# A change to a kernel

A Trainium2 kernel in Tile. Each change is traced through the code before it is run; then its result is given, and at the end why.

## The inputs

From the reference program:

~~~python
D_MODEL = 2048
BATCH = 1
SEQ = 512
DEPTH = 1
DEC_BATCH = 8
DEC_SEQ = 1
PAST_LEN = 256
PAGE_SIZE = 128
M_HEADS = 4
M_DK = 128
M_DV = 256
F_HEADS = 8
F_DH = 128
D_FF = 5632
CONV_W = 3
CHUNK = 128
Q_BLOCK = 128
NORM_EPS = 1e-6
M_QK = M_HEADS * M_DK
M_V = M_HEADS * M_DV
F_W = F_HEADS * F_DH
SPLIT_SIZES = (M_QK, M_QK, M_V, M_V, M_HEADS, M_HEADS, F_W, F_W, F_W, F_HEADS, D_MODEL, D_MODEL)
SPLIT_POINTS = tuple(sum(SPLIT_SIZES[:i + 1]) for i in range(len(SPLIT_SIZES) - 1))
P_IN = sum(SPLIT_SIZES)
IDX_M_FORGET = 5
IDX_F_FORGET = 9
kernel_name = 'hybrid_mlstm_fox_convffn_adaln_step'
~~~

The reference program's inputs, by name, type and shape:

~~~text
x_prompt: float32 [1, 512, 2048]
x_sample: float32 [8, 1, 2048]
c_prompt: float32 [1, 2048]
c_sample: float32 [8, 2048]
cache_k: float32 [1, 20, 128, 8, 128]
cache_v: float32 [1, 20, 128, 8, 128]
cache_logf: float32 [1, 20, 128, 8]
page_table: int32 [8, 2]
state_C: float32 [1, 8, 4, 256, 128]
state_n: float32 [1, 8, 4, 128]
state_m: float32 [1, 8, 4]
state_conv: float32 [1, 8, 2, 5632]
w_ada: float32 [1, 2048, 12288]
b_ada: float32 [1, 12288]
norm1_w: float32 [1, 2048]
w_in: float32 [1, 2048, 10256]
b_in: float32 [1, 10256]
m_hnorm_w: float32 [1, 1024]
f_qnorm_w: float32 [1, 128]
f_knorm_w: float32 [1, 128]
w_proj_a: float32 [1, 1024, 2048]
w_proj_b: float32 [1, 1024, 2048]
w_out: float32 [1, 2048, 2048]
norm2_w: float32 [1, 2048]
w_ffn_in: float32 [1, 2048, 11264]
conv_w: float32 [1, 3, 5632]
conv_b: float32 [1, 5632]
w_ffn_out: float32 [1, 5632, 2048]
~~~

## The kernel

This version passes the check below. Parts that the changes do not touch are left out, as marked.

~~~python
from contextlib import ExitStack
import numpy as np
import concourse.bass as bass
import concourse.tile as tile
from concourse import mybir
from concourse._compat import with_exitstack
from concourse.masks import make_identity
F32 = mybir.dt.float32
F32R = mybir.dt.float32r
BF16 = mybir.dt.bfloat16
I32 = mybir.dt.int32
AF = mybir.ActivationFunctionType
# ... lines 13 to 23 left out
FH = 8
# ... lines 25 to 51 left out
def tile_hybrid_step(ctx: ExitStack, tc: tile.TileContext, I, O):
# ... lines 53 to 56 left out
    wp = ctx.enter_context(tc.tile_pool(name="wp", bufs=3))
    hp = ctx.enter_context(tc.tile_pool(name="hp", bufs=2 * KC))
    sp = ctx.enter_context(tc.tile_pool(name="sp", bufs=33))
    tp = ctx.enter_context(tc.tile_pool(name="tp", bufs=4))
    pa = ctx.enter_context(tc.tile_pool(name="pa", bufs=2, space=bass.MemoryType.PSUM))
    pm = ctx.enter_context(tc.tile_pool(name="pm", bufs=4, space=bass.MemoryType.PSUM))
# ... lines 63 to 71 left out
    def st(name, dt=F32):
        return sp.tile([P, 528], dt, tag="s", name=nm(name))
    def pt(name, dt=F32):
        return sp.tile([P, 528], dt, tag="p", name=nm(name), bufs=9)
# ... lines 76 to 78 left out
        return pm.tile([P, 512], F32, tag="mm", name=nm(name))
# ... lines 80 to 120 left out
    sel = mconst([P, FH], "sel", F32R)
    V.tensor_tensor(sel, ident[:, :FH], ident[:, 32:32 + FH], op=ALU.add)
    def raw_tile():
        return wp.tile([P, 1024], F32, tag="raw", name=nm("raw"), bufs=7)
    def wraw(src):
        raw = raw_tile()
# ... lines 127 to 129 left out
    def wtwo(raw, n=1024):
# ... lines 131 to 134 left out
    def wsplit(src, raw=None):
# ... lines 136 to 153 left out
    def dense(src, xs, name, raw=None):
# ... lines 155 to 490 left out
    raw = raws.pop(0)[0]
# ... lines 492 to 578 left out
        def put(j, f, *a):
            todo[j].append(on(f, *a))
# ... lines 581 to 711 left out
    lfg = mconst([P, NS * NPG, FH], "lfg")
# ... lines 713 to 744 left out
    lfx = mconst([FH, NS], "lfx")
# ... lines 746 to 755 left out
    def g_cumsum():
# ... lines 757 to 769 left out
        mm, m = cm[cur][:MH, :SEQ], cm[1 - cur][:MH, :SEQ]
# ... lines 771 to 777 left out
        nf = st("nf")[:FH, :SEQ]
        S.mul(nf, psf[32:40, :], -1.0)
        R["nF"] = rows_r(nf, FH)
# ... lines 781 to 798 left out
        for hh in range(MH):
# ... lines 800 to 818 left out
        hh = H.i
# ... lines 820 to 826 left out
        H.masks = nmb, dg
    def m_decay(H):
        hh = H.i
        nmb, dg = H.masks
        H.masks = None
        H.we = tiny("we")
        S.activation(H.we[:, :NB], aT[:, :, hh], AF.Exp, bias=nmb[:, SEQ - 1:SEQ])
        H.dts = []
# ... lines 835 to 862 left out
        H.pr = tiny("pr")
# ... lines 864 to 866 left out
        hh = H.i
# ... lines 868 to 870 left out
        H.ssc = ssc = tiny("ssc")
        H.sden = sden = tiny("sden")
# ... lines 873 to 899 left out
        hh = H.i
        Db, Ib = scb[:, hh, 0], scb[:, hh, 1]
        dv = tiny("dv")
        H.cq = cq = tiny("cq")
# ... lines 904 to 933 left out
        H.rd = rd = st("rd")
# ... lines 935 to 956 left out
        H.kt = st("kt")
# ... lines 958 to 966 left out
        H.kt = H.vt = None
# ... lines 968 to 970 left out
        for e in range(2):
            t = H.hm[e][:, SEQ:N]
            V.tensor_tensor(cq[:, e * NS:(e + 1) * NS], cq[:, e * NS:(e + 1) * NS], Ib, op=ALU.mult)
            V.tensor_tensor(t, H.v[e][:, SEQ:N], ssc[:, :NS], op=ALU.mult)
            V.tensor_tensor(t, t, cq[:, e * NS:(e + 1) * NS], op=ALU.add)
            V.tensor_tensor(t, t, sden[:, :NS], op=ALU.mult)
        sq = [pt("sq") for _ in range(2)]
        for e in range(2):
            S.activation(sq[e][:, :N], H.hm[e][:, :N], AF.Square)
        V.tensor_tensor(sq[0][:, :N], sq[0][:, :N], sq[1][:, :N], op=ALU.add)
        H.sq = parts_r(sq[0], V)
    def m_out(H, follows):
        between = [on(m_masks, follows), on(m_decay, follows)] if follows else ()
        r = rsqrt(sums_r(H.sq), 1.0 / 256, add=H.rd, between=between)
        H.rd = None
        for e in range(2):
            t = H.hm[e]
            V.tensor_tensor(t[:, :N], t[:, :N], r[:, :N], op=ALU.mult)
            V.scalar_tensor_tensor(t[:, :N], t[:, :N], col(C_HN + H.i * 2 + e), H.o[e][:, :N],
                                   op0=ALU.mult, op1=ALU.mult)
            ya.append(split(sp, "s", t, "ya"))
        if H.i == MH - 1:
            G.dma_start(O["ns"], nso)
    def three(ps, w, x, first, last):
        for i, (a, b) in enumerate(((w[0], x[0]), (w[0], x[1]), (w[1], x[0]))):
            T.matmul(ps, a, b, start=(first and i == 0), stop=(last and i == 2))
    pending += ada_steps(G1)
    calls[:] = 0, 1, 3
    mheads = [Head() for _ in range(MH)]
    for hh, H in enumerate(mheads):
        H.i, H.vt, H.hm, H.v, H.o = hh, [], [], [], []
        H.q = m_proj("q")
        H.k = m_proj("k")
        if hh == 0:
            bg += [on(m_masks, H), on(m_decay, H)]
        else:
            bg += [None, None]
        bg += [on(m_rows, H), None, None, None]
        for j in range(NB):
            bg += [on(m_scores, H, j), None]
        bg += [on(m_dots, H)]
        H.v = [m_proj("v"), m_proj("v")]
        bg += [None, on(m_values, H, 0), on(m_values, H, 1), on(m_states, H), None, on(m_den, H), None, on(m_bound, H),
               on(m_keys, H), None, None, None, on(m_num, H, 0), None, on(m_num, H, 1), None, on(m_state, H)]
        H.o = [m_proj("o"), m_proj("o")]
        follows = mheads[hh + 1] if hh + 1 < MH else None
        bg += [None] * 9 + [on(m_tokens, H)] + [None] * 6 + [on(m_out, H, follows)]
    H = mheads = follows = None
    dmg = dram([KC, P, N], "dmg")
    def w_gate(j, which):
        i = 1 + 24 + 24 + which * KC + j
        acc = dense(I["w_in"][i], h, "gate")
        sg = st("sgm")
        S.activation(z2(sg), acc, AF.Sigmoid, bias=col(C_BIN + i - 1))
        return sg
    assert not pending
    pending += ada_steps(SC2)
    calls[:] = 0, 1, 2
    sgs = []
    while bg:
        sgs.append(w_gate(len(sgs), 0))
    NG = len(sgs)
    hX = {n: [None] * 8 for n in range(1, 8)}
    for i in range(8):
        (ah, al), (bh, bl) = h[i], h[8 + i]
        hX[1][i], hX[2][i], hX[3][i] = (ah[:, :HN], al[:, :HN]), (bh[:, :HN], bl[:, :HN]), (bh[:, HN:N], bl[:, HN:N])
    dxf = dp.tile([16, P, 528], F32R, tag="dxf", name="dxf")
    def h_sums(i):
        u = [pt("hu") for _ in range(2)]
        for t, c in zip(u, (i, 8 + i)):
            V.tensor_tensor(t[:, :N], h[c][0][:, :N].bitcast(F32), h[c][1][:, :N].bitcast(F32), op=ALU.add)
        b11, b12, b21, b22 = (t[:, o:o + HN] for t in u for o in (0, HN))
        V.tensor_tensor(b11, b11, b12, op=ALU.subtract)
        V.tensor_tensor(b12, b22, b12, op=ALU.subtract)
        V.scalar_tensor_tensor(b22, b22, -1.0, b11, op0=ALU.mult, op1=ALU.subtract)
        V.scalar_tensor_tensor(b21, b22, -1.0, b21, op0=ALU.mult, op1=ALU.subtract)
        for n, f in ((5, b11), (6, b22), (7, b12), (4, b21)):
            t = st("hf", F32R) if n in (5, 6) else pt("hf", F32R)
            hX[n][i] = hi, lo = parts_of(t)
            S.copy(hi, f)
# ... lines 1051 to 1057 stand in the diff
        def __init__(self, gates):
            self.gates = gates
            super().__init__([I["w_in"][49 + g] for g in gates], hX, ORDER)
        def temp(self, name):
            return pt(name)
        def c11(self):
            V.tensor_tensor(self.tt[:, :HN], self.z, self.tt[:, :HN], op=ALU.add)
        def c12(self):
            V.tensor_tensor(self.tg[:, :HN], self.y, self.tg[:, :HN], op=ALU.add)
        def c22(self):
            V.tensor_tensor(self.tt[:, HN:N], self.x, self.tt[:, HN:N], op=ALU.add)
        def out(self, e):
            g = self.gates[e]
            parts = (self.tt[:, :HN], self.tg[:, :HN]) if e == 0 else (self.tg[:, HN:N], self.tt[:, HN:N])
            for z, t in enumerate(parts):
                o = slice(z * HN, (z + 1) * HN)
                if g < KC:
                    V.tensor_tensor(t, t, self.pa[e][:, o], op=ALU.mult)
                G.dma_start((dmg[g] if g < KC else dsg[g - KC])[:, o], t)
        def after(self, r):
            if r > 10:
                return
            b = [col(C_BIN + 48 + g) for g in self.gates]
            if r == 7:
                S.activation(self.tg[:, HN:N], self.x, AF.Sigmoid, bias=b[1], scale=-1.0)
                self.pa = []
                for g in self.gates:
                    self.pa.append(pt("pao") if g < KC else None)
                    if g < KC:
                        nc.sync.dma_start(self.pa[-1][:, :N], dmg[g])
            if r == 8:
                S.activation(self.tt[:, HN:N], self.tt[:, HN:N], AF.Sigmoid, bias=b[1], scale=-1.0)
                S.activation(self.tt[:, :HN], self.tt[:, :HN], AF.Sigmoid, bias=b[0])
                S.activation(self.tg[:, :HN], self.tg[:, :HN], AF.Sigmoid, bias=b[0])
            if r == 9:
                self.out(1)
            if r == 10:
                self.out(0)
                self.__dict__.clear()
    dv = dram([FH, P, N], "dv")
    class ValuePair(GatePair):
        def __init__(self, heads):
            self.heads = heads
            self.chunks = [25 + 3 * hh + 2 for hh in heads]
            Pair.__init__(self, [I["w_in"][i] for i in self.chunks], hX, ORDER)
        def out(self, e):
            hh = self.heads[e]
            parts = (self.tt[:, :HN], self.tg[:, :HN]) if e == 0 else (self.tg[:, HN:N], self.tt[:, HN:N])
            for z, t in enumerate(parts):
                o = slice(z * HN, (z + 1) * HN)
                G.dma_start(dv[hh][:, o], t)
                G.dma_start(O["vT"][:, hh, o], t)
        def after(self, r):
            if r > 10:
                return
            b = [col(C_BIN + i - 1) for i in self.chunks]
            if r == 7:
                S.activation(self.tg[:, HN:N], self.x, AF.Identity, bias=b[1], scale=-1.0)
            if r == 8:
                S.activation(self.tt[:, HN:N], self.tt[:, HN:N], AF.Identity, bias=b[1], scale=-1.0)
                S.activation(self.tt[:, :HN], self.tt[:, :HN], AF.Identity, bias=b[0])
                S.activation(self.tg[:, :HN], self.tg[:, :HN], AF.Identity, bias=b[0])
            if r == 9:
                self.out(1)
            if r == 10:
                self.out(0)
                self.__dict__.clear()
    dqk = dram([2, FH, P, N], "dqk")
    qwc = mconst([P, 1], "qwc")
    V.tensor_scalar(qwc, col(C_QN), -DK ** -0.5, None, op0=ALU.mult)
    nkw = mconst([P, 1], "nkw")
    V.tensor_scalar(nkw, col(C_KN), -1.0, None, op0=ALU.mult)
    mask_m = lt = None
    qkS = mconst([P, 2, 2, NS, 4], "qkS", tag="m2")
    qS, kS = qkS[:, 0], qkS[:, 1]
    class QueryPair(GatePair):
        def __init__(self, hh):
            self.hh = hh
            self.chunks = [25 + 3 * hh, 25 + 3 * hh + 1]
            self.sq, self.parts = {}, {}
# ... lines 1138 to 1180 left out
    def rows_load():
        root["x"], root["r"] = pt("xr"), pt("rb")
        for e in range(2):
            o = slice(e * 64, e * 64 + 64)
            Y.dma_start(root["x"][:, o].rearrange("p (h n) -> p h n", h=FH),
                              dqk[e, :, :, SEQ:N].rearrange("h p n -> p h n"))
            Y.dma_start(root["r"][:, o].rearrange("p (h n) -> p h n", h=FH),
# ... lines 1188 to 1203 left out
    def s_load(i):
# ... lines 1205 to 1208 left out
        W.k[i] = qb, kps
# ... lines 1210 to 1214 left out
    W = Pages()
    W.v, W.k = {}, {}
    sc = mconst([P, NPG, NS, FH], "sc", tag="m1")
    def s_scores(i, part):
        e, b = divmod(i, NS)
        qb, kps = W.k[i]
# ... lines 1221 to 1224 left out
        elif part == 0:
            V.tensor_tensor(kps, kps, qb[:, :512].unsqueeze(1).to_broadcast([P, NPG, 512]), op=ALU.mult)
        else:
            V.tensor_reduce(sc[:, :, b, e * 4:e * 4 + 4], kps.rearrange("p g (h d) -> p g h d", h=4),
                            axis=AX.X, op=ALU.add)
        if part == NPG - 1:
            del W.k[i]
    def run(fs):
        for f in fs:
            f()
    root = {}
    dss, drr = dram([2, FH, N], "dss"), dram([2, FH, N], "drr")
    def f_load(H):
        H.q, H.k, H.rq, H.rk, H.v = (st("fi") for _ in range(5))
        for t, src in ((H.q, dqk[0, H.i]), (H.rq, drr[0, H.i].partition_broadcast(P)), (H.k, dqk[1, H.i]),
                       (H.rk, drr[1, H.i].partition_broadcast(P)), (H.v, dv[H.i])):
            Y.dma_start(t[:, :N], src)
    def f_norm(H):
        for t, w, r in ((H.q, qwc, H.rq), (H.k, nkw, H.rk)):
            V.scalar_tensor_tensor(t[:, :N], t[:, :N], w, r[:, :N], op0=ALU.mult, op1=ALU.mult)
        H.rq = H.rk = None
    def f_keys_out(H):
        Y.dma_start(O["kT"][:, H.i, :], H.k[:, :N])
    heads = []
    for hh in range(FH):
        H = Head()
        H.i, H.p, H.pt, H.fs, H.sm, H.tp = hh, [], {}, {}, {}, {}
        heads.append(H)
    H = None
    gates = list(range(NG, KC + NB2))
    others = [GatePair(gates[2 * i:2 * i + 2]) for i in range(len(gates) // 2)]
    others[1:1] = [ValuePair((2 * i, 2 * i + 1)) for i in range(FH // 2)]
    units = []
    for hh in range(FH):
        units += [QueryPair(hh), others.pop(0)]
    units += others
    late_ada = {}
    def late_load(k):
        late_ada[k] = [wraw(I["w_ada"][k * P:(k + 1) * P, SH2 * DM + e * 1024:SH2 * DM + (e + 1) * 1024])
                       for e in range(2)]
    def late_product(k):
        if k == 0:
            late_ada["ps"] = mm_ps("adp")
        raw = late_ada.pop(k)
        ada_mm(late_ada["ps"], [(k, raw[g // 2][:, g % 2 * 512:(g % 2 + 1) * 512], k == 0, k == KC - 1)
                                for g in range(4)], False)
        if k == KC - 1:
            late_ada["sb"] = ada_out(late_ada.pop("ps"), 4)
    def late_turn():
        ada_store(SH2, late_ada.pop("sb"))
    t0, tq = 7 * (len(units) - 2), 7 * (2 * FH)
    halves = [(j, e) for j in range(NB2, KC) for e in range(2)]
    gw = {}
    def gate_load(n):
        if n < len(halves):
            j, e = halves[n]
            gw[n] = raw_tile()
            Y.dma_start(gw[n], I["w_in"][1 + 24 + 24 + KC + j][:, e * 1024:(e + 1) * 1024])
    def gate_cast(n):
        if n < len(halves):
            raw = gw[n]
            gw[n] = raw, *(wp.tile([P, 1024], F32R, tag=t, name=nm(t)) for t in ("wh", "wl"))
            S.copy(gw[n][1], raw)
    def gate_low(n):
        if n < len(halves):
            raw, wh, wl = gw[n]
            V.tensor_tensor(wl, raw, wh.bitcast(F32), op=ALU.subtract)
            gw[n] = wh, wl
    def gate_split(n):
        gate_cast(n)
        gate_low(n)
    def upper():
        ups = st("ups")
        G.memset(ups[:, :P], 1.0)
        G.affine_select(ups[:, :P], ups[:, :P], pattern=[[-1, P]], compare_op=ALU.is_gt, fill=0.0,
                        base=0, channel_multiplier=1)
        W.ups = ups
    late_steps = {7 * (KC + 2): late_turn, tq + 2: root_load, tq + 5: root_make, tq + 8: rows_load, tq + 11: rows_make,
                  tq + 15: lambda: (s_rows(0), s_rows(1)), t0 + 9: lambda: (hX.pop(5), f_load(heads[0]), upper()),
                  t0 + 8: lambda: (gate_load(0), gate_load(1)),
# ... lines 1305 to 1311 stand in the diff
    late_steps = {t: on(run, f) for t, f in late_steps.items()}
    for k in range(KC):
        late_steps.update({7 * (1 + k) + 3: on(late_load, k), 7 * (1 + k) + 6: on(late_product, k)})
    early = {}
    for j in range(KC):
        if j == KC - 3:
            early = {c: wraw(I["w_pa"][c]) for c in range(j, KC)}
        if j == KC - 2:
            units[0].load((1, 0), (1, 1))
        if j == KC - 1:
            units[0].load((0, 0), (0, 1))
        acc = dense(I["w_pa"][j], ya, "pa", raw=early.pop(j, None))
        if j == KC - 1:
            with tc.high_priority():
                units[0].ahead(-2)
                units[0].ahead(-1)
        if j < NG:
            t = sgs[j]
            V.tensor_tensor(z2(t), acc, z2(t), op=ALU.mult)
        else:
            t = pt("pao")
            S.copy(z2(t), acc)
        G.dma_start(dmg[j], t[:, :N])
        if j % 2 == 0 and j < KC - 2:
            h_sums(j // 2)
        if j == KC - 3:
            h_sums(KC // 2 - 1)
    assert not pending
    ya = sgs = t = None
    T, V, S = (Ordered(tc, e) for e in (T, V, S))
    for n in (7, 4):
        for i in range(8):
            t = st("hf", F32R)
            G.dma_start(t[:, :N], dxf[i + 8 * (n == 4)][:, :N])
            hX[n][i] = parts_of(t)
    run_pairs(units, late_steps, 0)
    hX = units = t = None
    G, Y = (Ordered(tc, e) for e in (G, Y))
    lfd = mconst([FH, NS, FH], "lfd")
    V.tensor_tensor(lfd, lfx.unsqueeze(2).to_broadcast([FH, NS, FH]),
                    ident[:FH, :FH].unsqueeze(1).to_broadcast([FH, NS, FH]), op=ALU.mult)
    lg4 = lfg.rearrange("p (b g) h -> p g b h", g=NPG)
    sbias = mconst([P, NPG, NS, FH], "sbias", tag="m0")
    def s_offsets():
        ups = W.ups
        psb = mm_ps("sbias")
        o0 = psb[:, 0:64].rearrange("p (b h) -> p b h", b=NS)
        o1 = psb[:, 64:128].rearrange("p (b h) -> p b h", b=NS)
        T.matmul(o0, ups[:, :P], lg4[:, 0], start=True, stop=False)
        T.matmul(o0, ones, lg4[:, 1], start=False, stop=False)
        T.matmul(o0, ones[:FH, :], lfd, start=False, stop=True)
        T.matmul(o1, ups[:, :P], lg4[:, 1], start=True, stop=False)
        T.matmul(o1, ones[:FH, :], lfd, start=False, stop=True)
        W.ps = psb
        W.ups = None
    def s_keep():
        V.tensor_copy(sbias, W.ps[:, :128].rearrange("p (g b h) -> p g b h", g=NPG, b=NS))
        W.ps = None
    vS = mconst([P, FH, NS], "vS")
    Y.dma_start(vS, dv[:, :, SEQ:N].rearrange("h p n -> p h n"))
    yf = []
    def highs(src, name, n):
        hi, lo = st(name + "h", F32R), st(name + "l", F32R)
        S.copy(hi[:, :n], src[:, :n])
        return hi, lo
    def lows(parts, src, n):
        hi, lo = parts
        V.tensor_tensor(lo[:, :n], src[:, :n], hi[:, :n].bitcast(F32), op=ALU.subtract)
    def f_split(H):
        H.qr, H.kr = highs(H.q, "fq", SEQ), highs(H.k, "fk", SEQ)
    def f_split_low(H):
        lows(H.qr, H.q, SEQ)
        lows(H.kr, H.k, SEQ)
    def f_values(H):
        H.ps = ps = mm_ps("vtp")
        for j in range(NB):
            T.transpose(ps[:, j * P:(j + 1) * P], H.v[:, j * P:(j + 1) * P], ident)
        H.vt = highs(ps, "fv", 3 * P)
        H.last = st("last")
        S.copy(H.last[:, :P], ps[:, 3 * P:])
        H.v = None
    def f_values_low(H):
        lows(H.vt, H.ps, 3 * P)
        H.ps = None
    def f_forget(H):
        psb = spread(R["nF"], H.i, "nFb")
        H.nf = st("nfb")
# ... lines 1399 to 1405 left out
            three(ps[:, :n], [t[:, i * P:n] for t in H.qr], [t[:, :n] for t in H.kr], True, False)
        T.matmul(ps[:, i * P:n], identb, mask_f, start=False, stop=True)
        H.fs[i] = ps
    def f_max(H, i):
        n = (i + 1) * P
        ps = H.fs.pop(i)
        s = st("fs")
        sm = tiny("sm")
        V.tensor_tensor_reduce(s[:, :n], ps[:, :n], H.nf[:, :n], -1.0, 3e38, ALU.add, ALU.min, sm[:, 0:1])
        S.activation(s[:, :n], s[:, :n], AF.Exp, bias=sm[:, 0:1], scale=-1.0, accum_out=sm[:, 1:2])
        H.p.append(s)
        H.sm[i] = sm
        if i == NB - 1:
            H.q = H.k = H.v = H.qr = H.kr = H.nf = None
    def f_scale(H, i):
        n = (i + 1) * P
        s, sm = H.p[i], H.sm.pop(i)
        V.reciprocal(sm[:, 1:2], sm[:, 1:2])
        V.tensor_scalar(s[:, :n], s[:, :n], sm[:, 1:2], None, op0=ALU.mult)
    def f_turn(H, j):
        w = SEQ - j * P
        ps = mm_ps("fPT")
        for b, c in ((j, 0),) if j != 1 else ((1, 0), (3, w)):
            for i in range(b, NB):
                T.transpose(ps[:, c + (i - b) * P:c + (i - b + 1) * P], H.p[i][:, b * P:(b + 1) * P], ident)
        H.pt[j] = highs(ps, "fp", w)
        H.tp[j] = ps
        if j == 1:
            S.copy(H.last[:, P:2 * P], ps[:, w:w + P])
    def f_turn_low(H, j):
        lows(H.pt[j], H.tp.pop(j), SEQ - j * P)
    def f_attend(H, j):
        if j == 0:
            H.y = mm_ps("fy")
        o = slice(j * P, (j + 1) * P)
        if j < NB - 1:
            three(H.y[:, j * P:], [t[:, o] for t in H.vt], [t[:, :SEQ - j * P] for t in H.pt.pop(j)], j == 0, False)
            H.p = None
            return
        T.matmul(H.y[:, j * P:], H.last[:, :P], H.last[:, P:2 * P], start=False, stop=True)
    def f_result(H):
        yf.append(st("yf"))
        S.copy(yf[-1][:, :SEQ], H.y)
        H.vt = H.last = H.y = None
    pp = st("pp")
    yS = mconst([P, NS, FH], "yS")
    def s_bias():
        V.tensor_tensor(sc, sc, sbias, op=ALU.add)
    def s_turn():
        pqk = pt("pqk")[:, :64]
        V.tensor_tensor(pqk.rearrange("p (b e h) -> p e b h", b=NS, e=2), qS, kS, op=ALU.mult)
        W.ps = ps = mm_ps("sS")
        for g in range(NPG):
            T.transpose(ps[:64, g * P:(g + 1) * P], sc[:, g].rearrange("p b h -> p (b h)"), ident)
        T.matmul(ps[:64, 256:257], pqk, ones[:, 0:1], start=True, stop=True)
    def s_max():
        ps = W.ps
        W.sm = sm = tiny("smx")
        V.tensor_reduce(sm[:64, 0:1], ps[:64, :257], axis=AX.X, op=ALU.max)
        V.tensor_scalar(sm[:64, 0:1], sm[:64, 0:1], -1.0, None, op0=ALU.mult)
        S.activation(pp[:64, :257], ps[:64, :257], AF.Exp, bias=sm[:64, 0:1], accum_out=sm[:64, 1:2])
        W.ps = None
    def s_scale():
        sm = W.sm
        V.reciprocal(sm[:64, 1:2], sm[:64, 1:2])
        V.tensor_scalar(pp[:64, :257], pp[:64, :257], sm[:64, 1:2], None, op0=ALU.mult)
        W.sm = None
    def s_weights():
        W.ps = ps = mm_ps("sPT")
        for g in range(NPG):
            T.transpose(ps[:, g * 64:(g + 1) * 64], pp[:64, g * P:(g + 1) * P], ident[:64, :64])
        T.matmul(ps[:, 128:192], pp[:64, 256:257].to_broadcast([64, P]), ident[:64, :64], start=True, stop=True)
        G.memset(pp[:, :512], 0.0)
    def s_places():
        ps = W.ps
        V.tensor_tensor(yS, ps[:, 128:192].rearrange("p (b h) -> p b h", b=NS),
                         vS.rearrange("p h b -> p b h"), op=ALU.mult)
        pz = pp[:, :512].rearrange("p (g b i) -> p g b i", g=NPG, b=NS)
        V.tensor_copy(pz[:, :, :, :FH], ps[:, :128].rearrange("p (g b h) -> p g b h", g=NPG, b=NS))
        W.pz = pz
        W.ps = None
    def s_gather(i):
        e, g, b = i // 8 % 2, i // 4 % 2, i // 16 * 4 + i % 4
        W.v[i] = (pt if i // 4 % 2 else st)("vp")
        gather(W.v[i][:, :512], I["cache_v"], idx_h[e][:, b * NPG + g:b * NPG + g + 1])
    def s_attend(n):
        g = n % 2
        if g == 0:
            W.o = mm_ps("sO")
        for b4 in range(4):
            T.matmul(W.o[32 * b4:32 * b4 + 32, :], W.pz[:, g, n // 4 * 4 + b4, :], W.v.pop(n * 4 + b4)[:, :512],
                     start=(g == 0), stop=(g == NPG - 1), tile_position=(0, 32 * b4))
    def s_copy():
        W.ob = pt("ob")
        S.copy(W.ob[:, :512], W.o)
    def s_heads(i):
        W.ps = ps = mm_ps("sOT")
        for h4 in range(4):
            T.transpose(ps[:, h4 * P:(h4 + 1) * P], W.ob[:, h4 * P:(h4 + 1) * P], ident)
    def s_add(i):
        bg4, e = divmod(i, 2)
        ps = W.ps
        W.ps = None
        for h4 in range(4):
            hh = e * 4 + h4
            V.tensor_tensor(yS[:, bg4 * 4:bg4 * 4 + 4, hh], yS[:, bg4 * 4:bg4 * 4 + 4, hh],
                            ps[:, h4 * P:(h4 + 1) * P].rearrange("p (b i) -> p b i", b=4)[:, :, hh], op=ALU.add)
    plan = {}
    def put(s, f, *a):
        plan.setdefault(s, []).append(on(f, *a))
    def y_split(hh):
        yf[hh] = highs(yf[hh], "yf", SEQ), yf[hh]
    def y_low(hh):
        yf[hh], src = yf[hh]
        lows(yf[hh], src, SEQ)
    def y_sample(hh):
# ... lines 1522 to 1532 stand in the diff
        put(b + 2, f_split, H)
        put(b + 3, f_values, H)
        put(b + 4, f_split_low, H)
        put(b + 5, f_values_low, H)
        for s, i in ((8, 0), (9, 1), (11, 2), (12, 3)):
            put(b + s, f_scores, H, i)
            put(b + s + 1, f_max, H, i)
            put(b + s + 3, f_scale, H, i)
        for j in range(3):
            put(b + 19 + j, f_turn, H, j)
            put(b + 21 + j, f_turn_low, H, j)
# ... lines 1544 to 1578 stand in the diff
        mg[j] = st("sgm")
        nc.sync.dma_start(mg[j][:, :N], dsg[j])
    def gate_out(j, acc):
        t = st("sgm")
        S.activation(z2(t), acc, AF.Identity, bias=col(C_BIN + 48 + KC + j))
        done.append(lambda: Y.dma_start(dsg[j], t[:, :N]))
    done = []
    for n, (j, e) in enumerate(halves):
        if e == 0:
            acc = acc_ps("gate")
        wh, wl = gw.pop(n)
        for k in range(8):
            xh, xl = h[8 * e + k]
            o = slice(k * P, (k + 1) * P)
            for i, (a, b) in enumerate(((wh, xh), (wh, xl), (wl, xh))):
                for z in range(2):
                    T.matmul(acc[:, z, :HN], a[:, o], b[:, z * HN:(z + 1) * HN],
                             start=(e == 0 and k == 0 and i == 0), stop=(e == 1 and k == 7 and i == 2))
            if k in (1, 4) and done:
                done.pop(0)()
            if k == 2:
                gate_cast(n + 2)
            if k == 4:
                gate_low(n + 2)
            if k == 3:
                gate_load(n + 4)
            run(plan.pop(8 * n + k, ()))
        if e == 1:
            done.append(on(gate_out, j, acc[:, :, :HN]))
    while done:
        done.pop(0)()
    assert not plan, plan
    acc = wh = wl = gw = None
    T, V, S, G, Y = nc.tensor, nc.vector, nc.scalar, nc.gpsimd, nc.sync
    order = [j for i in range(8) for j in (i, 8 + i)]
    for j in order[:4]:
        fetch_gate(j)
    h = None
    mX = {n: [None] * 8 for n in range(1, 8)}
    def hl_parts(pool, tag, src, n=N):
        hi, lo = (pool.tile([P, 528], F32R, tag=tag, name=nm("mf")) for _ in range(2))
        S.copy(hi[:, :n], src[:, :n])
        V.tensor_tensor(lo[:, :n], src[:, :n], hi[:, :n].bitcast(F32), op=ALU.subtract)
        return [(hi[:, o:o + HN], lo[:, o:o + HN]) for o in (0, HN)]
    def m_first(i):
        a = mg[i]
        hi, lo = mX[1][i] = parts_of(st("mf", F32R))
        S.copy(hi, a[:, :HN])
        V.tensor_tensor(lo, a[:, :HN], hi.bitcast(F32), op=ALU.subtract)
    def m_second(i):
        mX[2][i], mX[3][i] = hl_parts(hp, "hl", mg[8 + i])
    def quarters(i):
        return [t[:, o:o + HN] for t in (mg[i], mg[8 + i]) for o in (0, HN)]
    def m_sums(i, part):
        b11, b12, b21, b22 = quarters(i)
        if part == 0:
            V.tensor_tensor(b11, b11, b12, op=ALU.subtract)
            V.tensor_tensor(b12, b22, b12, op=ALU.subtract)
        if part == 1:
            V.scalar_tensor_tensor(b22, b22, -1.0, b11, op0=ALU.mult, op1=ALU.subtract)
        if part == 2:
            V.scalar_tensor_tensor(b21, b22, -1.0, b21, op0=ALU.mult, op1=ALU.subtract)
    def m_parts(i, n):
        if n == 5:
            mX[5][i], mX[7][i] = hl_parts(hp, "hl", mg[i])
            return
        f = quarters(i)[3 if n == 6 else 2]
        t = (st if i == 7 else pt)("mf", F32R)
        hi, lo = mX[n][i] = parts_of(t)
        S.copy(hi, f)
        V.tensor_tensor(lo, f, hi.bitcast(F32), op=ALU.subtract)
        if i < 7:
            G.dma_start(dxf[i + 8 * (n == 4)][:, :N], t[:, :N])
    def m_forms(i):
        m_sums(i, 0)
        m_second(i)
        m_sums(i, 1)
        m_parts(i, 5)
        m_sums(i, 2)
        m_parts(i, 6)
# ... lines 1659 to 1749 left out
    for n, j in enumerate(order):
# ... lines 1751 to 1768 left out
        if j >= NB2:
# ... lines 1770 to 1807 left out
        raw = raws.pop((u, o, e))
# ... lines 1809 to 1811 left out
        wh, wl, raw = w
        V.tensor_tensor(wl, raw, wh.bitcast(F32), op=ALU.subtract)
# ... lines 1814 to 1874 left out
        at = st("at")
# ... lines 1876 to 1897 left out
    def beside(some, e, z, ks=range(8)):
# ... lines 1899 to 1916 left out
        at = part[f]
# ... lines 1918 to 1953 left out
    casts, some = [], []
# ... lines 1955 to 1961 left out
    some = [(0, 0, ws[0]), (0, 1, ws[1])]
# ... lines 1963 to 1975 left out
    ws, some = [], []
# ... lines 1977 to 1986 left out
    some = None
# ... lines 1988 to 2105 left out
        raw, b4 = {}, []
# ... lines 2107 to 2233 left out
_OUTS = {
    "yT": [P, KC, N], "kT": [P, FH, N], "vT": [P, FH, N], "lf": [FH, N],
# ... lines 2236 to 2238 left out
def _pack(inp):
# ... lines 2240 to 2260 left out
    for h in range(FH):
# ... lines 2262 to 2278 left out
    d["cache_logf"] = a["cache_logf"].reshape(-1, FH)
# ... lines 2280 to 2308 left out
    I = {k: nc.dram_tensor("in_" + k, v.shape, mybir.dt.from_np(v.dtype), kind="ExternalInput").ap()
         for k, v in arrays.items()}
# ... lines 2311 to 2315 left out
~~~

## The check

Each version is built for the chip and then run in the instruction-level simulator with its race detector on. The run must end, and the outputs must be finite and agree with the reference within bounds. A version can fail by a data race, a semaphore race, a deadlock, NaN or inf, wrong values, a read of memory that it has not written, or a refusal by the build. The simulator fills memory that was never written with NaN and refuses most reads of bytes that still belong to an earlier tile. Tile gives a tile its slot at its first write; tiles of one tag take their slots in the order in which the code first writes them, while other ready work may be reordered; a deadlock over slots is found when the kernel is built. The race detector takes semaphore waits and drains, with what follows from them, as order. Queue order serves between TensorE's matmuls and transposes, except in the row-tile case below; on another engine it does not order a compute instruction's write after an earlier compute instruction's read, whatever the distance. It also counts as data races, when nothing orders them, two engines on one PSUM bank and 32-partition quadrant, reads included; two matmuls from different row tiles of one tiling mode into one bank and quadrant; and two Pool instructions in which different Q7 cores both read or both write the same 16 partitions, the cores being counted from each operand's start partition. A wait on an engine's compute instruction covers its earlier compute instructions. Most reads of SBUF or PSUM bytes last written under another tensor's name are refused, padding included.

## Change 1, to the kernel above

~~~diff
--- before.py
+++ after.py
@@ -1051,7 +1051,7 @@
             V.tensor_tensor(lo, f, hi.bitcast(F32), op=ALU.subtract)
             if n in (7, 4):
                 G.dma_start(dxf[i + 8 * (n == 4)][:, :N], t[:, :N])
-    NB2 = 6
+    NB2 = 8
     assert (NG + NB2) % 2 == 0
     dsg = dram([KC, P, N], "dsg")
     class GatePair(Pair):
@@ -1305,7 +1305,7 @@
                   t0 + 10: lambda: (gate_load(2), gate_load(3)), t0 + 12: on(s_load, 4),
                   t0 + 11: on(gate_split, 0), t0 + 13: lambda: (gate_split(1), f_norm(heads[0]))}
     late_steps = {t: [f] for t, f in late_steps.items()}
-    pages = ((133, 142), (138, 147), (143, 152), (148, 156))
+    pages = ((133, 143), (140, 150), (147, 157), (152, 162))
     for i, (a, b) in enumerate(pages):
         for t, f in ((a, on(s_load, i)), (b, on(s_scores, i, 0)), (b + 2, on(s_scores, i, 1))):
             late_steps.setdefault(t, []).append(f)
@@ -1522,11 +1522,11 @@
         hi, lo = yf[hh]
         S.copy(hi[:, SEQ:N], yS[:, :, hh])
         V.tensor_tensor(lo[:, SEQ:N], yS[:, :, hh], hi[:, SEQ:N].bitcast(F32), op=ALU.subtract)
-    HP = 18
+    HP = 13
     for hh, H in enumerate(heads):
         b = 1 + hh * HP
         if hh:
-            put(b - 18, f_load, H)
+            put(b - 13, f_load, H)
             put(b, f_norm, H)
         put(b + 1, f_forget, H)
         put(b + 4, f_keys_out, H)
@@ -1544,35 +1544,35 @@
         for j in range(NB):
             put(b + 26 + j, f_attend, H, j)
         put(b + 31, f_result, H)
-        put(max(124 + 4 * hh, b + 31), y_split, hh)
-        put(max(124 + 4 * hh, b + 31) + 1, y_low, hh)
+        put(max(96 + 4 * hh, b + 31), y_split, hh)
+        put(max(96 + 4 * hh, b + 31) + 1, y_low, hh)
     put(3, s_offsets)
     put(5, s_keep)
     for i in range(4, 16):
-        b = 8 + 14 * (i - 4) // 2
+        b = 8 + 11 * (i - 4) // 2
         if b > 11:
             put(b - 11, s_load, i)
         put(b, s_scores, i, 0)
         put(b + 2, s_scores, i, 1)
-    put(92, s_bias)
-    put(95, s_turn)
-    put(97, s_max)
-    put(99, s_scale)
-    put(100, s_weights)
-    put(102, s_places)
+    put(71, s_bias)
+    put(74, s_turn)
+    put(76, s_max)
+    put(78, s_scale)
+    put(79, s_weights)
+    put(81, s_places)
     for i in range(12):
-        put(92 + i, s_gather, i)
+        put(72 + i, s_gather, i)
     for n in range(8):
-        t = 104 + 6 * n
+        t = 83 + 5 * n
         put(t, s_attend, n)
         for i in range(n * 4 + 12, min(n * 4 + 16, 32)):
-            put(t + 1 + i % 4 * 6 // 5, s_gather, i)
+            put(t + 1 + i % 4 * 5 // 5, s_gather, i)
         if n % 2:
             put(t + 2, s_copy)
-            put(t + 5, s_heads, n // 2)
-            put(t + 7, s_add, n // 2)
+            put(t + 4, s_heads, n // 2)
+            put(t + 6, s_add, n // 2)
     for hh in range(FH):
-        put(157 if hh < FH - 1 else 159, y_sample, hh)
+        put(125 if hh < FH - 1 else 127, y_sample, hh)
     H = None
     mg = [None] * KC
     def fetch_gate(j):
~~~

### Trace

1. The hunks, in order.
- `NB2` 6 to 8: `gates`, `halves`, the unit count, `t0`, DRAM `dsg`, length of the final gate loop.
- `pages`: steps of `s_load` and `s_scores` for pages 0 to 3; `sc`, `W.k`.
- `HP` 18 to 13, `f_load` at `b - 13`: overlap of heads; tag "s" (33 slots), tag "mm" (4 PSUM banks).
- `y_split` base 124 to 96: tag "s".
- Page spacing 14 to 11, `s_bias` to `s_places` earlier: `sc`, `sbias`, `pp`, `W.ps`, "mm".
- `s_gather`, `s_attend`, `s_copy`, `s_heads`, `s_add`, `y_sample` retimed: tags "s", "p" (9 slots), "mm", `yS`.

2. Does the plan fit the loop? `halves` has 2 × 8 = 16 entries, so `plan.pop(8 * n + k)` covers steps 0 to 127. Head 7 has b = 92: `f_result` and `y_split` need 123 and max(124, 123) = 124, `y_low` 125, `y_sample` 127. The last `s_add` is at 118 + 6 = 124, before `y_sample` at 125. `y_low(6)` is at 121. `assert not plan` holds. The parity of `NG + NB2` is unchanged.

3. Late steps. The unit count is 8 + 4 + (16 + NB2 − NG)/2, which grows by one. `t0 + 12` carries `s_load(4)`. Before: the last `s_scores` part at 158, and `s_load(4)` after `s_scores(0)` at 144. With NG = 2: 22 units, t0 = 140, last step below 154 + a tail; with NG = 0: 23 units, t0 = 147, range to 160. After, t0 = 154 for NG = 0, range to 167, and the last part at 164 fits the same range plus 7. `rows_make` at 123 and `s_rows` at 127 precede page 0 at 133. `s_load` and `run_pairs` are left out, so the slots of the page tiles cannot be counted.

4. Scores. b = 8 + 11(i − 4)//2: i = 4 gives 8 (load in the late steps), i = 5 gives 13 (load at 2), i = 15 gives 68, its reduce at 70. `s_bias` at 71 reads `sc` after the last `tensor_reduce` and after `s_keep` at 5. Live pages: load to reduce spans 13 steps at spacing 5.5, three at once; before, 13 at spacing 7, two to three at once. At step b of page i the loads come from later i in the same `put` loop. Whether a third page finds room depends on `s_load`, which is left out.

5. The shared `W.ps`. `s_turn` 74, `s_max` 76, `s_scale` 78, `s_weights` 79, `s_places` 81. `s_heads` at 92, 102, 112, 122 and `s_add` at 94, 104, 114, 124. `s_attend(n)` at 83 + 5n needs gathers 4n to 4n + 3: the first twelve land at 72 to 83, gathers 8 to 11 being needed at 93; later ones at t + 1 to t + 4, three groups ahead. `W.o` is reassigned at even n: `s_copy` at 90 precedes `s_attend(2)` at 93. `W.ob` is read at 92, replaced at 100. Every Python name is filled before use.

6. PSUM tag "mm", 4 slots, lifetime from first write to last read.
- Per head: nFb from b+1 (reader left out, taken as immediate), vtp b+3 to b+5, fs b+8..9, 9..10, 11..12, 12..13, fPT0 b+19..21, fPT1 b+20..22, fPT2 b+21..23, fy b+26..31.
- Modulo 13: fPT at 6-8, 7-9, 8-10; fy at 0-5; nFb 1; vtp 3-5; fs 8-9, 9-10, 11-12, 12-0.
- At phase 8 the older head runs first: `f_turn(2)` is put before `f_turn_low(0)`? The loop puts j = 0 first, so `f_turn_low(H, 0)` at b+21 precedes `f_turn(H, 2)`. fPT0 frees, fPT2 is written, then fs0: fPT1, fPT2, fs0, three live.
- Phase 9: `f_turn_low(1)` frees fPT1; for the newer head `f_max(0)` was put before `f_scores(1)`, so fs0 frees first: fPT2, fs1. The heads peak at three.

7. Sample tiles on top. Phase of step s is (s − 1) mod 13. sS 74..76 is phases 8 to 10: at 74, fPT1, fPT2, fs0 and sS make four, which fits. sPT 79..81 is phases 0 to 2: fy, nFb, sPT, three. sO lives 83..90, 93..100, 103..110, 113..120; sOT 92..94, 102..104, 112..114, 122..124.
- Step 87, phase 8: three plus sO, four. Step 86: fPT0, fPT1, sO.
- Steps 92 to 94: fy, sOT, nFb at 93, then sO: four if nFb is still live. Step 95: vtp, fy, sO.
- Step 100, phase 8: three plus sO, four.
- Step 103: fs2, sOT, sO. Step 104: fs3 replaces fs2.
- Step 112 (head 7, b+20): fPT0, fPT1, sOT. Step 113: fPT1, fPT2, sOT, sO, four; no head 8 exists.
The count never reaches five.

8. Tag "s", 33 slots, where HP raises pressure. Head lifetimes, relative to b: q, k from −13 to 8; rq, rk −13 to 0; v −13 to 3; nf 1 to 13; qr, kr four tiles 2 to 12; vt two tiles and last 3 to 29; p four tiles 9..13 to 21; pt two each at 19, 20, 21 to 26, 27, 28; yf from 31.
At phase 8 (b+21 old, b+8 new, b−5 next): old vt and last 3, pt 6, p 4 = 13; new q, k, nf, qr, kr, vt, last = 2+1+4+3 = 10; next 5. Total 28, or less where q and k free after `f_scores(H, 0)` at b+8: Tile releases on the last access, so 26. Added are `pp` (first written at 76), `R["nF"]`, finished `yf`, and "vp" tiles.

9. Step 87, phase 8: old head 5 (b = 66), new head 6, next head 7 (loaded at 79). Finished heads 0 to 4 hold one `yf` each (head 4 at 53 + 31 = 84): 5. `pp`: 1. "vp" from `st`: gathers 8 to 11 (80 to 83, read at 93): 4; gathers 0 to 3 freed at 83. Sum: 26 + 5 + 1 + 4 = 36 before `R["nF"]` and any `gate_out` tile. The p tiles are still read by `f_turn(2)` after `highs`' sources are formed: the transposes free them before the copy of pt2 needs its slots. p[0] frees at b+19, p[1] at b+20 (j = 1 reads 1 to 3), p[2], p[3] at b+21.

10. Correction of step 9 with those releases. End of 86, leaving out head 6's q and k, which free at 87: old 3 + pt 4 + p 2 = 9; new nf, qr, kr, vt, last = 8; next 5; extras 10: 32. At 87 p frees 2, pt2 takes 2: 32. At 88 fs0 takes one: 33; 89: 34; 91: 35, 92: pt0 frees 2, the fourth p tile adds one. With `rows_r` parts possibly in "s" the count is higher still; that line is left out. Do any slots free earlier? qr, kr of head 6 free at 91 through TensorE, rq, rk of head 7 only at 92, v at 95, vp 8 to 11 at 93 through TensorE, whose ordered queue sits behind `f_scores`. The tile of `f_max(6, 1)` at 89 needs slot 34, and every release lies later in `Ordered` engine streams: `f_norm` is on VectorE behind it. pt0 frees at TensorE step 92, but `f_scores(2)` at 90 and the gate matmuls can run ahead: banks fs1, sO (freed by `s_copy` on ScalarE at 90, behind the Exp of step 89), fs2, fs3 fill all four, and `f_attend` at 92 needs a fifth for fy. The cycle closes.

11. Weighing. Indices, names and PSUM counts close; Tile orders the conflicting accesses here, so no race appears. The slot count of tag "s" reaches 34 against 33 at step 89, and ordered streams leave no release reachable. The uncertainty lies in the left-out `Ordered`, `st` users and `f_forget`. The forecast is a slot deadlock found at build.

Verdict before the run: it deadlocks (chance of passing: 25 in 100).

### Result

The version deadlocked.

~~~text
DeadlockException: Deadlock detected!
Tile fpl2128_14233 (needed by I-14268, InstTensorTensor from kernel.py::50) is waiting for a slot of tag 's' of pool 'sp' (bufs=33); all of that tag's slots are held by fi2089_14062, fi2090_14063, fi2091_14064, fi2092_14065, fi2093_14066, fkh2103_14117, fkl2104_14118, fph2119_14196, fph2123_14214, fph2127_14232, fpl2120_14197, fpl2124_14215, fqh2101_14114, fql2102_14115, fs2131_14249, fvh2050_13873, fvh2109_14141, fvl2051_13874, fvl2110_14142, last2052_13876, last2111_14144, nfb2098_14095, pp1800_12680, rows431_2659, vp2099_14097, vp2105_14122, vp2112_14146, vp2114_14161, yf1909_13208, yf1958_ [cut]
Tile raw2292_15201 (needed by I-15202, InstDMACopy from kernel.py::128) is waiting for a slot of tag 'raw' of pool 'wp' (bufs=7); all of that tag's slots are held by raw2071_13970, raw2113_14156, raw2142_14305, raw2254_14909, raw2261_14974, raw2273_15055, raw2280_15120.
Tile fS2145_14313 (needed by I-14314, InstMatmult from kernel.py::50) is waiting for a slot of tag 'mm' of pool 'pm' (bufs=4); all of that tag's slots are held by fPT2126_14229, fS2133_14253, fS2139_14288, sO2115_14165.
If the tiles on a line above must be live at the same time, raise bufs= for their tag or give some of them another tag.
  line 2312, in kernel: with tile.TileContext(nc) as tc:
~~~

## Trying a fix

Step 10 found it: with `HP = 13` tag "s" runs out at plan step 89. The waiting tile `fpl2128` is head 5's last `lows`; five `fi` and four `vp` tiles sit in the 33 slots. A repair must load, gather and split later, covering head 7's peak at 102 too.

~~~diff
--- before.py
+++ after.py
@@ -1527,5 +1527,5 @@
         b = 1 + hh * HP
         if hh:
-            put(b - 13, f_load, H)
+            put(b - 1, f_load, H)
             put(b, f_norm, H)
         put(b + 1, f_forget, H)
@@ -1545,6 +1545,6 @@
             put(b + 26 + j, f_attend, H, j)
         put(b + 31, f_result, H)
-        put(max(96 + 4 * hh, b + 31), y_split, hh)
-        put(max(96 + 4 * hh, b + 31) + 1, y_low, hh)
+        put(max(106 + 2 * hh, b + 31), y_split, hh)
+        put(max(106 + 2 * hh, b + 31) + 1, y_low, hh)
     put(3, s_offsets)
     put(5, s_keep)
@@ -1567,5 +1567,5 @@
         put(t, s_attend, n)
         for i in range(n * 4 + 12, min(n * 4 + 16, 32)):
-            put(t + 1 + i % 4 * 5 // 5, s_gather, i)
+            put(t + 3 + i % 4, s_gather, i)
         if n % 2:
             put(t + 2, s_copy)
~~~

Counted in program order, tag "s" now peaks at 33 of 33: at step 91, where head 7's five tiles come after `f_scores(3)` of head 6, and at 103, just before `s_attend(4)`. Tag "mm" stays at four, and the last `y_low` is at 124, before `y_sample`. The margin is nil, so a left-out user of the tag, or a fault beyond the loop, could still stop it; a pass is likelier. Chance of passing: 73 in 100.

The patched version passed the check.

The build and the simulator run pass, so the retimed plan fits 33 slots; the patched version was not run on a chip. The patch cures the fault. It gives up most of the load lead: `f_load` comes one step before `f_norm`, not 13, and gathers 12 to 31 come two steps later. The splits of heads 0 to 4 come later too; that of head 5 stays at 116, and those of heads 6 and 7 move to 118 and 123, two steps and one step earlier. "A repair must load, gather and split later" is too strong: any way to keep the tiles in "s" within its 33 slots, without overfilling another tag, serves. No run tested a hunk alone.

## Why change 1 failed

Tile gives a slot at the first write and frees it after the last use, so a stalled engine can keep the release it needs from running. Here VectorE stalls, PSUM banks stay held, and TensorE never reaches `f_attend` at 92 or `s_attend(2)` at 93. In the passing kernel `s_attend(2)` at 116 came before `f_scores` of head 6 at 117, so TensorE likely freed the gathers in time.

On a chip. The build stops while the instructions are being ordered, so no program exists and nothing reaches a chip.

The trace in hindsight. Step 10 decided it: slot 34 of tag "s" at step 89, which the message bears out. It got there through two errors in the count that cancel by step 88, the first item below, and with other slips that do not change the outcome.
- "pt 4 ... 32" at the end of 86 counts low halves before their first write and omits `rows431`, besides head 6's q and k, live until 87. The true counts are 33, 31, 33 for steps 86 to 88.
- "The tile of `f_max(6, 1)` at 89 needs slot 34": the low half of `f_turn_low(H, 2)`, put earlier in that step, needs it.
- "fs1, sO ... fs2, fs3 fill all four": `fPT2126` holds the fourth, and the bank of step 91 is the one refused.
- "89: 34; 91: 35" omits gathers 16 to 19, which `s_gather` also sends to `st`, at steps 89 to 92. They come after the refused tile in the code, so the first wait does not turn on them. The patched version moves them to 91 to 94.

Steps 3 and 4 rested on left-out lines and a guessed NG. Step 4's "two to three at once" for the earlier spacing of 7 is two: a page is live from b - 11 to b + 2, and the load of the next page but one comes at b + 3. The result settles that a `rows` tile, likely from the left-out `rows_r`, holds an "s" slot and that no release was reachable.

To carry over. When a schedule is compressed so that stages overlap more, count the live tiles of each shared tag step by step from first write to last read. Where the count passes `bufs`, check whether each releasing instruction can still run, or waits on the stalled one: directly, by the order of its engine, or through another shared tag, here a PSUM bank whose reader is stalled.
